# A change to a kernel

A Trainium2 kernel in Tile for eight cores. Each change is traced through the code before it is run; then its result is given, and at the end why.

## The inputs

From the reference program:

~~~python
D_MODEL = 1024
BATCH = 1
SEQ = 1024
DEPTH = 1
CHUNK = 64
N_META = 16
ATTN_HEADS = 8
ATTN_HEAD_DIM = 64
ATTN_WIDTH = ATTN_HEADS * ATTN_HEAD_DIM
Q_BLOCK = 128
SSM_WIDTH = 512
SSM_GROUP = 16
SSM_GROUPS = SSM_WIDTH // SSM_GROUP
SSM_STATE = 64
D_FF = 2816
CONV_WIDTH = 3
RMS_EPS = 1e-6
SPLITS = (ATTN_WIDTH, 2 * ATTN_WIDTH, 3 * ATTN_WIDTH, 3 * ATTN_WIDTH + ATTN_HEADS,
          3 * ATTN_WIDTH + ATTN_HEADS + SSM_WIDTH)
IN_WIDTH = 3 * ATTN_WIDTH + ATTN_HEADS + SSM_WIDTH + 2 * D_MODEL
kernel_name = "hybrid_fox_s5_convffn_meta"
_drawn_inputs = setup_float32
def setup_float32(seed: int = 0) -> dict:
    key = jax.random.key(0)
    ks = jax.random.split(key, 24)
    f32 = jnp.float32
    n = lambda k, shape, s: jax.random.normal(k, shape, f32) * s
    L = DEPTH
    log_dt = jax.random.uniform(ks[13], (L, SSM_GROUPS), f32, math.log(1e-3), math.log(1e-1))
    lam_im = jnp.broadcast_to(math.pi * jnp.arange(SSM_STATE, dtype=f32), (L, SSM_GROUPS, SSM_STATE))
    return {
        "x": jax.random.normal(ks[0], (BATCH, SEQ, D_MODEL), f32),
        "meta_tokens": n(ks[1], (N_META, D_MODEL), 1.0),
        "norm_mix_g": 1.0 + n(ks[2], (L, D_MODEL), 0.02),
        "w_in": n(ks[3], (L, D_MODEL, IN_WIDTH), D_MODEL ** -0.5),
        "b_forget": 2.0 + n(ks[4], (L, ATTN_HEADS), 0.5),
        "w_attn_out": n(ks[5], (L, ATTN_WIDTH, D_MODEL), ATTN_WIDTH ** -0.5),
        "ssm_lambda_re": -0.5 + n(ks[6], (L, SSM_GROUPS, SSM_STATE), 0.01),
        "ssm_lambda_im": lam_im + n(ks[7], (L, SSM_GROUPS, SSM_STATE), 0.01),
        "ssm_b_re": n(ks[8], (L, SSM_GROUPS, SSM_STATE, SSM_GROUP), (2 * SSM_GROUP) ** -0.5),
        "ssm_b_im": n(ks[9], (L, SSM_GROUPS, SSM_STATE, SSM_GROUP), (2 * SSM_GROUP) ** -0.5),
        "ssm_c_re": n(ks[10], (L, SSM_GROUPS, SSM_GROUP, SSM_STATE), SSM_STATE ** -0.5),
        "ssm_c_im": n(ks[11], (L, SSM_GROUPS, SSM_GROUP, SSM_STATE), SSM_STATE ** -0.5),
        "ssm_d": n(ks[12], (L, SSM_WIDTH), 1.0),
        "ssm_log_dt": log_dt,
        "w_glu": n(ks[14], (L, SSM_WIDTH, 2 * D_MODEL), SSM_WIDTH ** -0.5),
        "w_o": n(ks[15], (L, D_MODEL, D_MODEL), D_MODEL ** -0.5),
        "norm_ffn_g": 1.0 + n(ks[16], (L, D_MODEL), 0.02),
        "w_ffn_up": n(ks[17], (L, D_MODEL, 2 * D_FF), D_MODEL ** -0.5),
        "ffn_conv_w": n(ks[18], (L, CONV_WIDTH, 2 * D_FF), CONV_WIDTH ** -0.5),
        "ffn_conv_b": n(ks[19], (L, 2 * D_FF), 0.01),
        "w_ffn_down": n(ks[20], (L, D_FF, D_MODEL), D_FF ** -0.5),
        "norm_final_g": 1.0 + n(ks[21], (D_MODEL,), 0.02),
    }
def setup_float32(seed=0):
    import zlib
    import numpy as np
    out = dict(_drawn_inputs(seed))
    spreads = {}
    factors = {'norm_mix_g': 6.29,
     'ssm_lambda_re': 8.0,
     'ssm_lambda_im': 2.953,
     'ssm_b_re': 4.144,
     'ssm_b_im': 4.179,
     'ssm_c_re': 4.199,
     'ssm_c_im': 4.172,
     'ssm_log_dt': 3.037,
     'norm_ffn_g': 4.012,
     'ffn_conv_b': 8.0,
     'norm_final_g': 2.747}
    for name, (base, spread) in spreads.items():
        noise = np.random.default_rng([zlib.crc32(name.encode()), seed]).standard_normal(out[name].shape)
        drawn = base * np.exp(spread * noise) if base else spread * noise
        out[name] = __import__('jax').numpy.asarray(drawn.astype(out[name].dtype))
    for name, factor in factors.items():
        out[name] = (out[name] * factor).astype(out[name].dtype)
    return out
def setup_inputs():
    return {k: jnp.asarray(v).astype(jnp.bfloat16) for k, v in setup_float32(0).items()}
~~~

## The kernel

This version passes the check below.

~~~python
import math
from concourse import bass, mybir
from concourse.masks import make_identity
BF = mybir.dt.bfloat16
F32 = mybir.dt.float32
ACT = mybir.ActivationFunctionType
ALU = mybir.AluOpType
AX = mybir.AxisListType
D = 1024
L = 1040
NM = 16
KT = 8
CH4 = [(0, 272), (272, 256), (528, 256), (784, 256)]
NF = 22
NRING = 11
NRING2 = 11
EPS = 1e-6
MAGIC = 12582912.0
NEG = -1e30
TILES = [(128 * i, min(128, L - 128 * i)) for i in range(9)]
CH = [(0, 512), (512, 512), (1024, 16)]
R3 = [(0, 3), (3, 3), (6, 2)]
DEP = mybir.DependencyInfo(mybir.DependencyClass.Sync, mybir.DependencyReason.DATA)
def _ins(i):
    return getattr(i, 'ins', i)
def input_shard_spec():
    return {}
def kernel(tc, ins, outs):
    nc = tc.nc
    V, S, G, T, SY = nc.vector, nc.scalar, nc.gpsimd, nc.tensor, nc.sync
    pid = nc.partition_id()
    out = outs[0]
    from contextlib import ExitStack
    es = ExitStack()
    with es:
        sb = es.enter_context(tc.tile_pool(name="sb", bufs=1))
        cur = [sb]
        def tl(shape, dt, name, pool=None, **kw):
            return (pool or cur[0]).tile(shape, dt, name=name, **kw)
        kw = dict(allow_slow_non_contiguous=True)
        gx = tl([128, 2, 8, 130], BF, "gx")
        az = tl([128, 8, 130], BF, "az")
        xnT = tl([128, KT, L], BF, "xnT")
        def ovl(ap2, lo, n):
            a = ap2[:, lo : lo + n]
            return bass.AP(a.tensor, a.offset, [list(a.ap[0]), [128, 8], [1, n]])
        def a2a(dst, src, sem, acq):
            inc = cc.remote_dma_broadcast_einops(dst, src, remote_sem=sem, rearrange="R p S f -> S p R f")
            cc.wait_inc(sem, inc, acquire=[acq])
        ms = tc.manual_schedule()
        ms.__enter__()
        ident = tl([128, 128], BF, "ident")
        make_identity(nc, ident[:])
        ones_f = tl([128, 128], F32, "ones_f")
        V.memset(ones_f[:], 1.0)
        ones_b = tl([128, 128], BF, "ones_b")
        V.memset(ones_b[:], 1.0)
        tri = tl([128, 128], F32, "tri")
        G.affine_select(out=tri[:], in_=ones_f[:], pattern=[[1, 128]], compare_op=ALU.is_ge, fill=0.0, base=0, channel_multiplier=-1)
        zer = tl([128, 128], BF, "zer")
        V.memset(zer[:], 0.0)
        msk = tl([128, 128], BF, "msk")
        G.affine_select(out=msk[:], in_=zer[:], pattern=[[-1, 128]], compare_op=ALU.is_ge, fill=NEG, base=0, channel_multiplier=1)
        epsb = tl([128, 1], F32, "epsb")
        V.memset(epsb[:], EPS)
        idx = tl([128, 147], F32, "idx")
        G.iota(idx[:, 0:9], [[1, 9]], base=0, channel_multiplier=0, allow_small_or_imprecise_dtypes=True)
        G.iota(idx[:, 9:139], [[8, 130]], base=0, channel_multiplier=0, allow_small_or_imprecise_dtypes=True)
        G.iota(idx[:, 139:147], [[-1, 8]], base=7, channel_multiplier=0, allow_small_or_imprecise_dtypes=True)
        x = ins["x"][0]
        meta = ins["meta_tokens"]
        gmr = tl([8, 2, 128], BF, "gmr")
        S.dma_start(out=gmr[:, 0], in_=ins["norm_mix_g"].rearrange("o (k p) -> (o k) p", p=128))
        w_in = ins["w_in"][0].rearrange("(k p) n -> p k n", p=128)
        wall = tl([128, KT, 514], BF, "wall")
        V.memset(wall[:, :, 193:194], 0.0)
        SY.dma_start_transpose(out=xnT[:, :, 16:144], in_=x[0:128, :])
        SY.dma_start_transpose(out=xnT[:, :, 0:16], in_=meta[:, :])
        SY.dma_start_transpose(out=xnT[:, :, 144:272], in_=x[128:256, :])
        for lo, hi in ((256, 512), (512, 768), (768, 1024)):
            SY.dma_start_transpose(out=xnT[:, :, 16 + lo : 16 + hi], in_=x[lo:hi, :])
        for dst, base in ((0, 0), (64, 512), (128, 1024), (194, 1544)):
            S.dma_start(out=wall[:, :, dst : dst + 64], in_=w_in[:, :, bass.ds(pid * 64 + base, 64)])
        S.dma_start(out=wall[:, :, 192:193], in_=w_in[:, :, bass.ds(pid + 1536, 1)], **kw)
        lre = tl([128, 2], BF, "lre")
        lim = tl([128, 2], BF, "lim")
        ldt = tl([128, 2], BF, "ldt")
        bre = tl([128, 2, 16], BF, "bre")
        bim = tl([128, 2, 16], BF, "bim")
        cre = tl([32, 2, 64], BF, "cre")
        cim = tl([32, 2, 64], BF, "cim")
        g4 = bass.ds(pid * 4, 4)
        for h in range(2):
            src = ins["ssm_log_dt"][:, g4].rearrange("o (p g) -> o g p", g=2)[:, h, :]
            G.dma_start(out=ldt[64 * h : 64 * h + 64, :], in_=src.to_broadcast([64, 2]), **kw)
        G.dma_start(out=lre[:], in_=ins["ssm_lambda_re"][0, g4, :].rearrange("(p g) n -> (g n) p", g=2), **kw)
        G.dma_start(out=lim[:], in_=ins["ssm_lambda_im"][0, g4, :].rearrange("(p g) n -> (g n) p", g=2), **kw)
        G.dma_start(out=bre[:], in_=ins["ssm_b_re"][0, g4].rearrange("(p g) n c -> (g n) p c", g=2), **kw)
        G.dma_start(out=bim[:], in_=ins["ssm_b_im"][0, g4].rearrange("(p g) n c -> (g n) p c", g=2), **kw)
        for t, nm in ((cre, "ssm_c_re"), (cim, "ssm_c_im")):
            for p in range(2):
                src = ins[nm][0, bass.ds(pid * 4 + 2 * p, 2)].rearrange("g c n -> c g n")
                SY.dma_start(out=t[16 * p : 16 * p + 16], in_=src, **kw)
        bfg = tl([128, 1], BF, "bfg")
        SY.dma_start(out=bfg[:], in_=ins["b_forget"][:, bass.ds(pid, 1)].to_broadcast([128, 1]), **kw)
        dc1 = tl([32, 2], BF, "dc1")
        SY.dma_start(out=dc1[:], in_=ins["ssm_d"][0, bass.ds(pid * 64, 64)].rearrange("(p h) -> h p", p=2), **kw)
        for j in range(2):
            SY.dma_start(
                out=wall[:, :, 258 + 128 * j : 386 + 128 * j],
                in_=w_in[:, :, bass.ds(pid * 128 + 2056 + 1024 * j, 128)],
            )
        ms.__exit__(None, None, None)
        wat = tl([128, 4, D], BF, "wat")
        wgl = tl([128, 4, 2 * D], BF, "wgl")
        wo = tl([128, 8, D], BF, "wo")
        for h in range(2):
            SY.dma_start(out=wgl[:, 2 * h : 2 * h + 2], in_=ins["w_glu"][0, 256 * h : 256 * h + 256].rearrange("(k p) n -> p k n", p=128))
        SY.dma_start(out=wat[:], in_=ins["w_attn_out"][0].rearrange("(k p) n -> p k n", p=128))
        cvr = tl([44, 4, 128], BF, "cvr")
        SY.dma_start(out=cvr[:, 0:3], in_=ins["ffn_conv_w"][0].rearrange("j (f p) -> f j p", p=128))
        SY.dma_start(out=cvr[:, 3], in_=ins["ffn_conv_b"][0].rearrange("(f p) -> f p", p=128))
        SY.dma_start(out=gmr[:, 1], in_=ins["norm_ffn_g"].rearrange("o (k p) -> (o k) p", p=128))
        gl = tl([128, D], BF, "gl")
        SY.dma_start(out=gl[:], in_=ins["norm_final_g"].rearrange("(o d) -> o d", o=1).to_broadcast([128, D]), **kw)
        for h in range(2):
            SY.dma_start(out=wo[:, 4 * h : 4 * h + 4], in_=ins["w_o"][0, 512 * h : 512 * h + 512].rearrange("(k p) n -> p k n", p=128))
        rg = es.enter_context(tc.tile_pool(name="rg", bufs=NRING))
        w_up = ins["w_ffn_up"][0].rearrange("(k p) n -> p k n", p=128)
        sent = []
        def fetch(o, i):
            d = SY.dma_start(out=o, in_=i)
            if len(sent) >= 2:
                tc.add_manual_dep(_ins(d), _ins(sent[-2]).name, DEP)
            sent.append(d)
        order = []
        for g in range(NF // 2):
            order += [("u", g, 0), ("u", g, 1)] + ([("d", g - 1, 0)] if g else [])
        order.append(("d", NF // 2 - 1, 0))
        wt = {}
        def load(key, pool, name):
            kind, g, h = key
            w = wt[key] = pool.tile([128, 2048], BF, name=name)
            if kind == "u":
                fetch(w[:].rearrange("p (k n) -> p k n", k=KT), w_up[:, :, 2816 * h + 256 * g : 2816 * h + 256 * g + 256])
            else:
                fetch(w[:].rearrange("p (t n) -> p t n", t=2), ins["w_ffn_down"][0, 256 * g : 256 * g + 256, :].rearrange("(t p) n -> p t n", p=128))
        for key in order[0:NRING]:
            load(key, rg, "rg")
        psA = tc.tile_pool(name="psA", bufs=2, space=bass.MemoryType.PSUM)
        ps = psA.__enter__()
        def two():
            return ps.tile([128, 2, 512], F32, name="two")
        def one(dt=F32, w=512):
            return ps.tile([128, w], dt, name="one")
        def other(dt=F32, w=512):
            return ps.tile([128, w], dt, name="other")
        tm_cm = tc.tile_pool(name="tm", bufs=1)
        tm = tm_cm.__enter__()
        cur[0] = tm
        ms = tc.manual_schedule()
        ms.__enter__()
        def flat(t):
            return t[:].rearrange("a b c -> a (b c)")
        def bc(col, n):
            return col.unsqueeze(2).to_broadcast([col.shape[0], 2, n])
        NI = 147
        f2 = [128, 2]
        gmf = tl([128, KT, 2], BF, "gmf")
        lr, li, dt, aa, th, thn, u1, qa, qb, den, qre, qim = (
            tl(f2, F32, n) for n in "lr li dt aa th thn u1 qa qb den qre qim".split()
        )
        mag = tl([128, 2, NI], F32, "mag")
        ang = tl([128, 2, 2, NI], F32, "ang")
        angn = tl([128, 2, 2, NI], F32, "angn")
        sn = tl([128, 2, 2, NI], F32, "sn")
        sink = sn[:, 0, :, 9:139]
        cosk = sn[:, 1, :, 9:139]
        pw = tl([128, 2, 2, 17], F32, "pw")
        npw = tl([128, 2, 2, 17], F32, "npw")
        v1 = pw[:, 0, :, 1]
        bm = tl([128, 2, 2, 2, 16], F32, "bm")
        bmb = tl([128, 2, 2, 32], BF, "bmb")
        cm = tl([128, 2, 2, 2, 16], F32, "cm")
        tb = tl([128, 2, 2, 16], F32, "tb")
        cl = tl([128, 2, 2, 12, 32], BF, "cl")
        bv = tl([128, 2, 2, 8, 32], BF, "bv")
        tt1 = tl([128, 2, 9, 32], F32, "tt1")
        tt2 = tl([128, 2, 9, 32], F32, "tt2")
        q1 = tl([128, L], BF, "q1")
        k1 = tl([128, L], BF, "k1")
        q2 = tl([128, L], BF, "q2")
        k2 = tl([128, L], BF, "k2")
        rsB = tl([128, 1056], F32, "rsB")
        rsT = tl([32, 1056], F32, "rsT")
        rs = tl([128, 9], F32, "rs")
        va = tl([128, 9, 64], BF, "va")
        zf = tl([128, 9], F32, "zf")
        lf = tl([128, 9], F32, "lf")
        l1 = tl([128, 9], F32, "l1")
        bff = tl([128, 1], F32, "bff")
        rsU = tl([128, 260], F32, "rsU")
        ub = tl([128, 2, 260], BF, "ub")
        gt = tl([128, 2, L], BF, "gt")
        azs = tl([128, L], BF, "azs")
        w1 = tl([128, 2, 2, 2, 128], BF, "w1")
        w3 = tl([128, 2, 2, 128], BF, "w3")
        dcf = tl([128, 2], F32, "dcf")
        st = tl([128, 2, 2, 131], BF, "st")
        xs = tl([128, 2, 260], F32, "xs")
        ya, yb, sa, sbt = (tl([128, 2, 130], F32, n) for n in "ya yb sa sbt".split())
        m1, m2, m3, m4 = ang[:, 0, :, 0:130], ang[:, 1, :, 0:130], angn[:, 0, :, 0:130], angn[:, 1, :, 0:130]
        inc_ = tl([128, 10], F32, "inc_")
        ncum = tl([128, 9], F32, "ncum")
        sp = tl([128, 9, 3], BF, "sp")
        nm = tl([128, 10], F32, "nm")
        dmy = tl([128, 1], F32, "dmy")
        dena = tl([128, 10], F32, "dena")
        xlT = sb.tile([128, 8, 130], BF, name="xlT")
        for t, v in ((rs, 1.0), (zf, 0.0), (bm, 0.0), (cm, 0.0)):
            V.memset(t[:], v)
        V.memset(cl[:, :, :, 0:3, :], 0.0)
        V.memset(rsB[0:32, L:1056], 1.0)
        V.memset(inc_[:, 0:1], 0.0)
        V.memset(st[:, :, :, 0:1], 0.0)
        V.memset(q1[64:67, :], 1.0)
        def gain(eng, lo, hi):
            eng.tensor_tensor(wall[:, :, lo:hi], wall[:, :, lo:hi], gmf[:, :, 1:2].to_broadcast([128, KT, hi - lo]), ALU.mult)
        sqs = {}
        def square(c, eng):
            c0, n = CH4[c]
            sqs[c] = tm.tile([128, KT, 272], BF, name="sq", bufs=2)
            a = xnT[:, :, c0 : c0 + n]
            if eng is S:
                S.activation(sqs[c][:, :, 0:n], a, ACT.Square)
            else:
                V.tensor_tensor(sqs[c][:, :, 0:n], a, a, ALU.mult)
        pqs = []
        def proj(c):
            c0, n = CH4[c]
            if c % 2 == 0:
                pqs.append(two())
            pq = pqs[-1][:, c % 2, 0:n]
            for k in range(KT):
                T.matmul(pq, lhsT=wall[:, k, 0:128], rhs=xnT[:, k, c0 : c0 + n], start=(k == 0), stop=(k == KT - 1))
        def ssq(c):
            c0, n = CH4[c]
            pn = (one, other)[c % 2]()
            for k in range(KT):
                T.matmul(pn[:, 0:n], lhsT=ones_b[:], rhs=sqs[c][:, k, 0:n], start=(k == 0), stop=(k == KT - 1))
            S.activation(rsB[:, c0 : c0 + n], pn[:, 0:n], ACT.Abs_reciprocal_sqrt, scale=1.0 / D, bias=epsb[:])
        def rcol(c):
            c0, n = CH4[c]
            a, e = (c0 + 31) // 32 * 32, (c0 + n + 31) // 32 * 32
            if c == 3:
                e = 1024
                V.transpose(rsT[:, 1024:1056], rsB[0:32, 1024:1056])
            V.transpose(rsT[:, a:e], rsB[0:32, a:e])
        qks = {}
        def qmul(c):
            c0, n = CH4[c]
            qks[c] = tm.tile([128, 272], F32, name="qk", bufs=4)
            V.tensor_tensor(qks[c][:, 0:n], pqs[c // 2][:, c % 2, 0:n], rsB[:, c0 : c0 + n], ALU.mult)
        def qcopy(c):
            c0, n = CH4[c]
            S.copy(q1[0:64, c0 : c0 + n], qks[c][0:64, 0:n])
            S.copy(k2[0:64, c0 : c0 + n], qks[c][64:128, 0:n])
        def qsplit(c, eng):
            c0, n = CH4[c]
            sl = slice(c0, c0 + n)
            eng.tensor_tensor(q2[0:64, sl], qks[c][0:64, 0:n], q1[0:64, sl], ALU.subtract)
            eng.tensor_copy(k2[64:128, sl], k2[0:64, sl])
            eng.tensor_tensor(k2[64:128, sl], qks[c][64:128, 0:n], k2[64:128, sl], ALU.subtract)
            eng.tensor_copy(k1[0:64, sl], k2[0:64, sl])
            eng.tensor_copy(q2[64:128, sl], q1[0:64, sl])
        def cpx(dst, m, a, pa, b, pb):
            A = a.rearrange("z p h c -> z p (h c)").unsqueeze(2).to_broadcast([128, 2, m, 32])
            B = b.rearrange("z p h c -> z p (h c)").unsqueeze(2).to_broadcast([128, 2, m, 32])
            G.tensor_tensor(tt1[:, :, 0:m, :], A, pa.unsqueeze(3).to_broadcast([128, 2, m, 32]), ALU.mult)
            G.tensor_tensor(tt2[:, :, 0:m, :], B, pb.unsqueeze(3).to_broadcast([128, 2, m, 32]), ALU.mult)
            G.tensor_tensor(dst, tt1[:, :, 0:m, :], tt2[:, :, 0:m, :], ALU.add)
        gq = []
        def gate_mm(j, c):
            c0, n = CH4[c]
            pg = other()
            for k in range(KT):
                T.matmul(pg[:, 0:n], lhsT=wall[:, k, 258 + 128 * j : 386 + 128 * j], rhs=xnT[:, k, c0 : c0 + n], start=(k == 0), stop=(k == KT - 1))
            gq.append((j, c, pg))
        gss = {}
        def gate_mul(i):
            j, c, pg = gq[i]
            c0, n = CH4[c]
            gs = gss[i] = tm.tile([128, 272], F32, name="gs", bufs=2)
            V.tensor_tensor(gs[:, 0:n], pg[:, 0:n], rsB[:, c0 : c0 + n], ALU.mult)
        def gate_act(i):
            j, c, pg = gq[i]
            c0, n = CH4[c]
            S.activation(gt[:, j, c0 : c0 + n], gss[i][:, 0:n], ACT.Tanh, scale=0.5)
        pt = one(BF, 1024)
        T.transpose(pt[:, 0:8], gmr[:, 0], ident[0:8, 0:8])
        V.tensor_scalar(gmf[:, :, 0], pt[:, 0:8], 0.125, None, ALU.mult)
        V.tensor_copy(gmf[:, :, 1], pt[:, 0:8])
        S.activation(dt[:], ldt[:], ACT.Exp)
        wqk = wall[:, :, 0:128].rearrange("a k (h c) -> a k h c", h=2)
        V.tensor_tensor(wqk, wqk, gmf[:].unsqueeze(3).to_broadcast([128, KT, 2, 64]), ALU.mult)
        V.tensor_copy(lr[:], lre[:])
        V.tensor_copy(li[:], lim[:])
        V.tensor_tensor(aa[:], lr[:], dt[:], ALU.mult)
        V.scalar_tensor_tensor(th[:], li[:], 1.0 / (2.0 * math.pi), dt[:], ALU.mult, ALU.mult)
        V.tensor_scalar(thn[:], th[:], MAGIC, MAGIC, ALU.add, ALU.subtract)
        V.tensor_tensor(th[:], th[:], thn[:], ALU.subtract)
        for p in range(2):
            S.activation(mag[:, p, :], idx[:], ACT.Exp, scale=aa[:, p : p + 1])
        S.activation(dmy[:], epsb[:], ACT.Sin)
        square(0, V)
        proj(0)
        for p in range(2):
            for q in range(2):
                V.tensor_scalar(ang[:, q, p, :], idx[:], th[:, p : p + 1], 0.25 * q, ALU.mult, ALU.add)
        V.tensor_scalar(angn[:], ang[:], MAGIC, MAGIC, ALU.add, ALU.subtract)
        V.tensor_tensor(ang[:], ang[:], angn[:], ALU.subtract)
        S.activation(sn[:], ang[:], ACT.Sin, scale=6.283185)
        ssq(0)
        square(1, V)
        proj(1)
        V.tensor_tensor(qa[:], lr[:], lr[:], ALU.mult)
        V.tensor_tensor(qb[:], li[:], li[:], ALU.mult)
        V.tensor_tensor(den[:], qa[:], qb[:], ALU.add)
        V.reciprocal(den[:], den[:])
        gain(V, 128, 258)
        for q in range(2):
            G.tensor_tensor(pw[:, q, :, 0:9], mag[:, :, 0:9], sn[:, q, :, 0:9], ALU.mult)
            G.tensor_tensor(pw[:, q, :, 9:17], mag[:, :, 139:147], sn[:, q, :, 139:147], ALU.mult)
        G.tensor_scalar(npw[:], pw[:], -1.0, None, ALU.mult)
        for i in range(4):
            G.tensor_copy(dcf[32 * i : 32 * i + 32], dc1[:])
        G.memset(az[0:1, 0, 0:1], 0.0)
        cc_cm = tc.collective(replica_groups=[list(range(8))], sems=3, shared_outs=[gx[:], az[:]])
        cc = cc_cm.__enter__()
        sems = list(cc.sems)
        V.tensor_scalar(u1[:], pw[:, 1, :, 1], -1.0, None, ALU.add)
        V.tensor_tensor(qa[:], u1[:], lr[:], ALU.mult)
        V.tensor_tensor(qb[:], v1, li[:], ALU.mult)
        V.tensor_tensor(qa[:], qa[:], qb[:], ALU.add)
        V.tensor_tensor(qre[:], qa[:], den[:], ALU.mult)
        V.tensor_tensor(qb[:], u1[:], li[:], ALU.mult)
        V.tensor_tensor(qa[:], v1, lr[:], ALU.mult)
        V.tensor_tensor(qa[:], qa[:], qb[:], ALU.subtract)
        V.tensor_tensor(qim[:], qa[:], den[:], ALU.mult)
        for q, (b0, b1, op) in enumerate(((bre, bim, ALU.subtract), (bim, bre, ALU.add))):
            V.tensor_tensor(tb[:, 0], b0[:], bc(qre[:], 16), ALU.mult)
            V.tensor_tensor(tb[:, 1], b1[:], bc(qim[:], 16), ALU.mult)
            for h in range(2):
                hs = slice(64 * h, 64 * h + 64)
                V.tensor_tensor(bm[hs, q, :, h, :], tb[hs, 0], tb[hs, 1], op)
        square(2, S)
        ssq(1)
        square(3, V)
        proj(2)
        for q, t in enumerate((cre, cim)):
            pt = (one, other)[q](BF, 1024)
            T.transpose(pt[:, 0:32], t[:].rearrange("a g n -> a (g n)"), ident[0:32, 0:32])
            for h in range(2):
                hs = slice(64 * h, 64 * h + 64)
                (S.copy if q else V.tensor_copy)(cm[hs, q, :, h, :], pt[hs, 0:32].rearrange("a (p c) -> a p c", p=2))
        ssq(2)
        proj(3)
        ssq(3)
        S.activation(l1[:, 0:1], epsb[:], ACT.Softplus)
        cpx(bv[:, 0], 8, bm[:, 0], pw[:, 1, :, 9:17], bm[:, 1], npw[:, 0, :, 9:17])
        cpx(bv[:, 1], 8, bm[:, 0], pw[:, 0, :, 9:17], bm[:, 1], pw[:, 1, :, 9:17])
        pvs = []
        for t0, nt, mk in ((0, 5, one), (5, 4, other)):
            pv = mk()
            for i in range(t0, t0 + nt):
                p0, n = TILES[i]
                o = pv[0:n, 65 * (i - t0) : 65 * (i - t0) + 65]
                for k in range(KT):
                    T.matmul(o, lhsT=xnT[:, k, p0 : p0 + n], rhs=wall[:, k, 128:193], start=(k == 0), stop=(k == KT - 1))
            pvs.append((t0, nt, pv))
        vparts = []
        for t0, nt, pv in pvs:
            pvv = pv[:, 0 : 65 * nt].rearrange("a (c e) -> a c e", e=65)
            for n, a, b in ((128, 0, nt if t0 == 0 else 3),) + (((16, 3, 4),) if t0 else ()):
                vparts.append((n, pvv[0:n, a:b], slice(t0 + a, t0 + b), b - a))
        V.tensor_copy(bff[:], bfg[:])
        for c in range(4):
            rcol(c)
            qmul(c)
        for j in range(4):
            V.tensor_copy(rs[32 * j : 32 * j + 32, 0:8], rsT[:, 32 * j : 1024 : 128])
        V.tensor_copy(rs[0:16, 8:9], rsT[0:16, 1024:1025])
        for n, pz, ts, w in vparts:
            V.tensor_tensor(zf[0:n, ts], pz[:, :, 64], rs[0:n, ts], ALU.mult)
        V.tensor_scalar(zf[:], zf[:], bff[:], None, ALU.add)
        qcopy(0)
        S.activation(l1[:], zf[:], ACT.Softplus, scale=-1.0)
        for c in range(1, 4):
            qcopy(c)
        S.activation(dmy[:], epsb[:], ACT.Exp)
        gain(V, 258, 386)
        gain(G, 386, 514)
        cpx(cl[:, 0, :, 3:12, :], 9, cm[:, 0], pw[:, 1, :, 0:9], cm[:, 1], npw[:, 0, :, 0:9])
        qsplit(2, G)
        V.memset(zf[:], 0.0)
        V.tensor_scalar(zf[:, 0:8], l1[:, 0:8], -1.0, None, ALU.mult)
        V.tensor_scalar(zf[0:16, 8:9], l1[0:16, 8:9], -1.0, None, ALU.mult)
        qsplit(0, V)
        pu = ps.tile([128, 2, 512], F32, name="two")
        def umm(p):
            for k in range(KT):
                for j in range(4):
                    T.matmul(
                        pu[32 * j : 32 * j + 32, p, 0:260],
                        lhsT=wall[:, k, 194 + 32 * p : 226 + 32 * p],
                        rhs=xnT[:, k, j::4],
                        start=(k == 0),
                        stop=(k == KT - 1),
                        tile_position=(0, 32 * j),
                    )
        umm(0)
        pk = one()
        T.matmul(pk[:, 0:9], lhsT=tri[:], rhs=zf[:], start=True, stop=True)
        T.matmul(pk[:, 16:25], lhsT=ones_f[:], rhs=zf[:], start=True, stop=True)
        umm(1)
        V.tensor_tensor_scan(inc_[:, 1:10], ones_f[:, 0:9], pk[:, 16:25], 0.0, ALU.mult, ALU.add)
        V.scalar_tensor_tensor(ncum[:], inc_[:, 0:9], -1.0, pk[:, 0:9], ALU.mult, ALU.subtract)
        V.tensor_copy(sp[:, :, 0], ncum[:])
        for n, pz, ts, w in vparts[:1]:
            V.tensor_tensor(va[0:n, ts, :], pz[:, :, 0:64], rs[0:n, ts].unsqueeze(2).to_broadcast([n, w, 64]), ALU.mult)
        V.tensor_tensor(ncum[:], ncum[:], sp[:, :, 0], ALU.subtract)
        V.tensor_copy(sp[:, :, 1], ncum[:])
        for n, pz, ts, w in vparts[1:]:
            V.tensor_tensor(va[0:n, ts, :], pz[:, :, 0:64], rs[0:n, ts].unsqueeze(2).to_broadcast([n, w, 64]), ALU.mult)
        V.tensor_tensor(ncum[:], ncum[:], sp[:, :, 1], ALU.subtract)
        V.tensor_copy(sp[:, :, 2], ncum[:])
        for j in range(4):
            V.tensor_copy(rsU[32 * j : 32 * j + 32, :], rsB[32 * j : 32 * j + 32, j:L:4])
        V.tensor_tensor(ub[:], pu[:, 0:2, 0:260], rsU[:].unsqueeze(1).to_broadcast([128, 2, 260]), ALU.mult)
        V.tensor_copy(bmb[:].rearrange("a q p c -> a (q p c)"), bm[:].rearrange("a q p h c -> a (q p h c)"))
        gate_mm(0, 0)
        gate_mul(0)
        pr = two()
        px8 = one()
        prs = []
        for lo, tiles, o in ((0, range(0, 4), pr[:, 0]), (512, range(4, 8), pr[:, 1]), (1024, range(8, 9), px8[:])):
            for i in tiles:
                p0, n = TILES[i]
                T.matmul(o[64:67, p0 - lo : p0 - lo + n], lhsT=sp[0:n, i, :], rhs=ident[0:n, 0:n], start=True, stop=True)
            prs.append((lo, min(512, L - lo), o))
        for q, (lo, w, o) in enumerate(prs):
            S.copy(k1[64:67, lo : lo + w], o[64:67, 0:w])
        Ss, Ps, PTs, Os = {}, {}, {}, {}
        def scores(i):
            p0, n = TILES[i]
            w = p0 + n
            wt_ = min(w, 1024)
            pS = two()
            pX = None
            segs = [(flat(pS), c0, min(wt_, c0 + 512), 0) for c0 in range(0, wt_, 512)]
            if w > 1024:
                pX = other()
                segs.append((pX, 1024, w, 1024))
            qs = slice(p0, w)
            for pt_, c0, c1, off in segs:
                dg = c1 == w
                o = pt_[0:n, c0 - off : c1 - off]
                T.matmul(o, lhsT=q2[:, qs], rhs=k2[:, c0:c1], start=True, stop=False)
                T.matmul(o, lhsT=q1[0:67, qs], rhs=k1[0:67, c0:c1], start=False, stop=not dg)
                if dg:
                    T.matmul(pt_[0:n, p0 - off : w - off], lhsT=ident[0:n, 0:n], rhs=msk[0:n, 0:n], start=False, stop=True)
            Ss[i] = (pS, pX, n, w, wt_)
        def mx(i):
            pS, pX, n, w, wt_ = Ss[i]
            a = nm[0:n, i : i + 1]
            V.tensor_reduce(a, flat(pS)[0:n, 0:wt_], AX.X, ALU.max, negate=True)
            if pX is not None:
                V.tensor_reduce(nm[0:n, 9:10], pX[0:n, 0 : w - 1024], AX.X, ALU.max, negate=True)
                V.tensor_tensor(a, a, nm[0:n, 9:10], ALU.min)
        def ex(i):
            pS, pX, n, w, wt_ = Ss[i]
            a = nm[0:n, i : i + 1]
            P = Ps[i] = tm.tile([128, L], BF, name="P", bufs=3)
            S.activation(P[0:n, 0:wt_], flat(pS)[0:n, 0:wt_], ACT.Exp, bias=a, accum_out=dena[0:n, i : i + 1])
            if pX is not None:
                S.activation(P[0:n, 1024:w], pX[0:n, 0 : w - 1024], ACT.Exp, bias=a, accum_out=dena[0:n, 9:10])
        def rec(i):
            n, w = Ss[i][2], Ss[i][3]
            d = dena[0:n, i : i + 1]
            if w > 1024:
                V.tensor_tensor(d, d, dena[0:n, 9:10], ALU.add)
            V.reciprocal(d, d)
        def tr(i):
            n = TILES[i][1]
            pT = one(BF, 1024)
            for j in range(i + 1):
                k0, kn = TILES[j]
                T.transpose(pT[0:kn, n * j : n * j + n], Ps[i][0:n, k0 : k0 + kn], ident[0:n, 0:n])
            PT = PTs[i] = tm.tile([128, 1024], BF, name="PT", bufs=3)
            nb = min(i + 1, 8)
            S.copy(PT[:, 0 : n * nb], pT[:, 0 : n * nb])
            if i == 8:
                S.copy(PT[0:16, 128:144], pT[0:16, 128:144])
        def pv_(i):
            p0, n = TILES[i]
            pO = other()
            for j in range(i + 1):
                kn = TILES[j][1]
                T.matmul(pO[0:n, 0:64], lhsT=PTs[i][0:kn, n * j : n * j + n], rhs=va[0:kn, j, :], start=(j == 0), stop=(j == i))
            rec(i)
            Os[i] = tm.tile([128, 64], BF, name="ao", bufs=3)
            V.tensor_scalar(Os[i][0:n, :], pO[0:n, 0:64], dena[0:n, i : i + 1], None, ALU.mult)
        def tr2(i):
            p0, n = TILES[i]
            pO = other(BF, 1024)
            T.transpose(pO[0:64, 0:n], Os[i][0:n, :], ident[0:n, 0:n])
            V.tensor_copy(azs[0:64, p0 : p0 + n], pO[0:64, 0:n])
        def s5_w1():
            pt = one(BF, 1024)
            for q in range(2):
                for p in range(2):
                    for b in range(2):
                        o = 128 * (4 * q + 2 * p + b)
                        T.transpose(pt[:, o : o + 128], bv[:, q, p, 4 * b : 4 * b + 4, :].rearrange("a s c -> a (s c)"), ident[:])
            S.copy(w1[:].rearrange("a q p b m -> a (q p b m)"), pt[:])
        def s5_px():
            px = two()
            for q in range(2):
                for p in range(2):
                    for b in range(2):
                        T.matmul(px[:, q, 130 * p : 130 * p + 130], lhsT=w1[:, q, p, b, :], rhs=ub[:, p, b::2], start=(b == 0), stop=(b == 1))
            S.copy(xs[:], px[:, :, 0:260])
            xre = xs[:, 0].rearrange("a (p k) -> a p k", p=2)
            xim = xs[:, 1].rearrange("a (p k) -> a p k", p=2)
            G.tensor_tensor(m1[:], xre, cosk, ALU.mult)
            G.tensor_tensor(m2[:], xim, sink, ALU.mult)
            G.tensor_tensor(ya[:], m1[:], m2[:], ALU.add)
            V.tensor_tensor(m3[:], xim, cosk, ALU.mult)
            V.tensor_tensor(m4[:], xre, sink, ALU.mult)
            V.tensor_tensor(yb[:], m3[:], m4[:], ALU.subtract)
        def s5_scan():
            for p in range(2):
                rho = mag[:, p, 8:9].to_broadcast([128, 130])
                V.tensor_tensor_scan(sa[:, p, :], rho, ya[:, p, :], 0.0, ALU.mult, ALU.add)
                V.tensor_tensor_scan(sbt[:, p, :], rho, yb[:, p, :], 0.0, ALU.mult, ALU.add)
            G.tensor_tensor(m1[:], sa[:], cosk, ALU.mult)
            G.tensor_tensor(m2[:], sbt[:], sink, ALU.mult)
            G.tensor_tensor(st[:, 0, :, 1:131], m1[:], m2[:], ALU.subtract)
            V.tensor_tensor(m3[:], sa[:], sink, ALU.mult)
            V.tensor_tensor(m4[:], sbt[:], cosk, ALU.mult)
            V.tensor_tensor(st[:, 1, :, 1:131], m3[:], m4[:], ALU.add)
        def s5_w3():
            p3 = other()
            for p in range(2):
                for d in range(2):
                    o = 128 * (2 * p + d)
                    for q in range(2):
                        for i in range(4):
                            m0 = 3 + 4 * d - i
                            T.matmul(
                                p3[32 * i : 32 * i + 32, o : o + 128],
                                lhsT=bmb[:, q, p, :],
                                rhs=cl[:, q, p, m0 : m0 + 4, :].rearrange("a s c -> a (s c)"),
                                start=(q == 0),
                                stop=(q == 1),
                                tile_position=(0, 32 * i),
                            )
            for p in range(2):
                V.scalar_tensor_tensor(w3[:, p, 0, :], ident[:], dcf[:, p : p + 1], p3[:, 256 * p : 256 * p + 128], ALU.mult, ALU.add)
                S.copy(w3[:, p, 1, :], p3[:, 256 * p + 128 : 256 * p + 256])
        def s5_y():
            pys = []
            for b3, nq, mk in ((0, 3, one), (3, 3, other), (6, 2, one)):
                py = mk()
                for qi in range(b3, b3 + nq):
                    b, j = qi // 4, qi % 4
                    js = slice(32 * j, 32 * j + 32)
                    for q in range(2):
                        for p in range(2):
                            T.matmul(
                                py[64 + 32 * p : 96 + 32 * p, 130 * (qi - b3) : 130 * (qi - b3) + 130],
                                lhsT=cl[:, q, p, 4 + 4 * b + j, :], rhs=st[:, q, p, 0:130], start=(q == 0), stop=False, tile_position=(0, 64 + 32 * p),
                            )
                    for b2 in range(b + 1):
                        for p in range(2):
                            T.matmul(
                                py[64 + 32 * p : 96 + 32 * p, 130 * (qi - b3) : 130 * (qi - b3) + 130],
                                lhsT=w3[:, p, b - b2, js], rhs=ub[:, p, b2::2], start=False, stop=(b2 == b), tile_position=(0, 64 + 32 * p),
                            )
                V.tensor_copy(rsB[64:128, 130 * b3 : 130 * (b3 + nq)], py[64:128, 0 : 130 * nq])
        NT = 9
        ok = lambda i: 0 <= i < NT
        gates = [(0, 2), (0, 3), (1, 0), (1, 1), (1, 2), (1, 3)]
        s5_w1()
        s5_px()
        qsplit(1, V)
        scores(0)
        mx(0)
        gate_act(0)
        scores(1)
        mx(1)
        ex(0)
        gate_mm(0, 1)
        gate_mul(1)
        gate_act(1)
        cpx(cl[:, 1, :, 3:12, :], 9, cm[:, 0], npw[:, 0, :, 0:9], cm[:, 1], npw[:, 1, :, 0:9])
        qsplit(3, G)
        for t in range(NT + 3):
            if 0 < t < NT:
                ex(t)
            if t == 8:
                S.activation(dmy[:], epsb[:], ACT.Gelu_apprx_tanh)
            if t >= 1 and ok(t + 1):
                scores(t + 1)
                mx(t + 1)
            if ok(t - 1):
                tr(t - 1)
            if ok(t - 2):
                pv_(t - 2)
            if ok(t - 3):
                tr2(t - 3)
            if t < 6:
                gate_mm(*gates[t])
                gate_mul(t + 2)
                gate_act(t + 2)
            if t == 1:
                s5_scan()
                G.tensor_copy(xlT[:], xnT[:, :, bass.ds(pid * 128 + 14, 130)])
            if t == 3:
                s5_w3()
            if t == 6:
                s5_y()
                inc = 0
                for j in range(2):
                    inc += cc.remote_dma_broadcast_einops(gx[:, j], ovl(gt[:, j], 14, 130), remote_sem=sems[0], rearrange="R p S f -> S p R f")
                cc.wait_inc(sems[0], inc, acquire=[gx[:]])
            if t == 8:
                S.activation(azs[64:128, :].rearrange("a (k q) -> a q k", q=8), rsB[64:128, 0:L].rearrange("a (q k) -> a q k", q=8), ACT.Gelu_apprx_tanh)
        a2a(az[0:64], ovl(azs[0:64, :], 14, 130), sems[2], az[0:64])
        a2a(az[64:128], ovl(azs[64:128, :], 14, 130), sems[1], az[64:128])
        cc_cm.__exit__(None, None, None)
        ms.__exit__(None, None, None)
        tm_cm.__exit__(None, None, None)
        psA.__exit__(None, None, None)
        cur[0] = es.enter_context(tc.tile_pool(name="lt", bufs=1, reuse_waits="tile"))
        fp = es.enter_context(tc.tile_pool(name="fp", bufs=3, reuse_waits="tile"))
        psB = es.enter_context(tc.tile_pool(name="psB", bufs=6, space=bass.MemoryType.PSUM, reuse_waits="tile"))
        def one(dt=F32, w=512):
            return psB.tile([128, w], dt, name="o")
        r2p = es.enter_context(tc.tile_pool(name="r2", bufs=NRING2, reuse_waits="tile"))
        cvf = tl([128, 4, 44], F32, "cvf")
        gff = tl([128, KT], F32, "gff")
        pt = one(BF, 1024)
        for j in range(4):
            T.transpose(pt[:, 44 * j : 44 * j + 44], cvr[:, j], ident[0:44, 0:44])
        T.transpose(pt[:, 176:184], gmr[:, 1], ident[0:8, 0:8])
        V.tensor_copy(cvf[:], pt[:, 0:176].rearrange("a (j f) -> a j f", j=4))
        V.tensor_copy(gff[:], pt[:, 176:184])
        aa2 = tl([128, 4, 130], BF, "aa2")
        zz2 = tl([128, 4, 130], BF, "zz2")
        for h in range(2):
            V.tensor_copy(zz2[64 * h : 64 * h + 64], az[64:128, h::2, :])
        for h in range(2):
            got = V.tensor_copy(aa2[64 * h : 64 * h + 64], az[0:64, h::2, :])
        sent = [got, got]
        for key in order[NRING : NRING + NRING2]:
            load(key, r2p, "r2")
        for key in order[NRING + NRING2 :]:
            load(key, rg, "rg")
        mg = tl([128, 8, 130], BF, "mg")
        for m in range(8):
            pb = one()
            for half in range(2):
                for r in range(4):
                    c0 = D * half + 128 * m
                    T.matmul(pb[:, 130 + 130 * half : 260 + 130 * half], lhsT=wgl[:, r, c0 : c0 + 128], rhs=zz2[:, r, :], start=(r == 0), stop=(r == 3))
            for r in range(4):
                T.matmul(pb[:, 0:130], lhsT=wat[:, r, 128 * m : 128 * m + 128], rhs=aa2[:, r, :], start=(r == 0), stop=(r == 3))
            t3 = fp.tile([128, 130], BF, name="t3")
            ta = fp.tile([128, 130], F32, name="ta")
            tb2 = fp.tile([128, 130], F32, name="tb2")
            S.activation(t3[:], pb[:, 260:390], ACT.Tanh, scale=0.5)
            V.scalar_tensor_tensor(tb2[:], t3[:], 1.0, pb[:, 130:260], ALU.add, ALU.mult)
            V.scalar_tensor_tensor(ta[:], gx[:, 0, m, :], 1.0, pb[:, 0:130], ALU.add, ALU.mult)
            V.scalar_tensor_tensor(tb2[:], gx[:, 1, m, :], 1.0, tb2[:], ALU.add, ALU.mult)
            V.scalar_tensor_tensor(mg[:, m, :], tb2[:], 0.5, ta[:], ALU.mult, ALU.add)
        dm = tl([128, 4], F32, "dm")
        S.activation(dm[:, 0:1], t3[:, 0:1], ACT.Abs_reciprocal_sqrt, scale=0.0, bias=epsb[:])
        h2 = tl([128, 8, 130], F32, "h2")
        sq = tl([128, 8, 130], BF, "sq2")
        for m in range(8):
            pb = one()
            for k in range(KT):
                T.matmul(pb[:, 0:130], lhsT=wo[:, k, 128 * m : 128 * m + 128], rhs=mg[:, k, :], start=(k == 0), stop=(k == KT - 1))
            V.scalar_tensor_tensor(h2[:, m, :], pb[:, 0:130], 0.5, xlT[:, m, :], ALU.mult, ALU.add)
            S.activation(sq[:, m, :], h2[:, m, :], ACT.Square)
        pn = one()
        for k in range(KT):
            T.matmul(pn[:, 0:130], lhsT=ones_b[:], rhs=sq[:, k, :], start=(k == 0), stop=(k == KT - 1))
        r2 = tl([128, 130], F32, "r2")
        S.activation(r2[:], pn[:, 0:130], ACT.Abs_reciprocal_sqrt, scale=1.0 / D, bias=epsb[:])
        xn2 = tl([128, 8, 130], BF, "xn2")
        for k in range(KT):
            V.scalar_tensor_tensor(xn2[:, k, :], h2[:, k, :], gff[:, k : k + 1], r2[:], ALU.mult, ALU.mult)
        S.activation(dm[:, 1:2], r2[:, 0:1], ACT.Silu)
        hhi = tl([128, 8, 128], BF, "hhi")
        hlo = tl([128, 8, 128], BF, "hlo")
        G.tensor_copy(hhi[:], h2[:, :, 2:130])
        G.tensor_tensor(hlo[:], h2[:, :, 2:130], hhi[:], ALU.subtract)
        og = wo
        cc = es.enter_context(tc.collective(replica_groups=[list(range(8))], sems=1, shared_outs=[og[:]]))
        sems = list(cc.sems)
        py = psB.tile([128, 2, 512], F32, name="py", bufs=1)
        at = tl([128, NF, 128], BF, "at")
        def up(f):
            rv, rt = (wt["u", f // 2, h][:].rearrange("p (k n) -> p k n", k=KT) for h in range(2))
            cs = slice(128 * (f % 2), 128 * (f % 2) + 128)
            pb = one()
            cv = []
            for h, w in ((0, rv), (1, rt)):
                o = pb[:, 130 * h : 130 * h + 130]
                for k in range(KT):
                    T.matmul(o, lhsT=w[:, k, cs], rhs=xn2[:, k, :], start=(k == 0), stop=(k == KT - 1))
                fi = 22 * h + f
                c = fp.tile([128, 128], F32, name=f"cv{h}")
                S.activation(c[:], o[:, 2:130], ACT.Identity, scale=cvf[:, 2, fi : fi + 1], bias=cvf[:, 3, fi : fi + 1])
                V.scalar_tensor_tensor(c[:], o[:, 1:129], cvf[:, 1, fi : fi + 1], c[:], ALU.mult, ALU.add)
                V.scalar_tensor_tensor(c[:], o[:, 0:128], cvf[:, 0, fi : fi + 1], c[:], ALU.mult, ALU.add)
                cv.append(c)
            sg = fp.tile([128, 128], F32, name="sg")
            S.activation(sg[:], cv[1][:], ACT.Silu)
            V.tensor_tensor(at[:, f], sg[:], cv[0][:], ALU.mult)
            if f == NF - 1:
                S.activation(dm[:, 2:3], sg[:, 0:1], ACT.Abs_reciprocal_sqrt, scale=0.0, bias=epsb[:])
        def down(f):
            rw = wt["d", f // 2, 0][:].rearrange("p (t n) -> p t n", t=2)
            for c in range(2):
                T.matmul(py[:, c, :], lhsT=at[:, f], rhs=rw[:, f % 2, 512 * c : 512 * c + 512], start=False, stop=(f == NF - 1))
        for m in range(8):
            o = py[:, m // 4, 128 * (m % 4) : 128 * (m % 4) + 128]
            T.matmul(o, lhsT=hhi[:, m, :], rhs=ident[:], start=(m % 4 == 0), stop=False)
            T.matmul(o, lhsT=hlo[:, m, :], rhs=ident[:], start=False, stop=False)
        for f in range(NF):
            up(f)
            if f >= 3:
                down(f - 3)
        for f in range(NF - 3, NF):
            down(f)
        fs = tl([128, 2], F32, "fs")
        fj = tl([128, 512], BF, "fj")
        for c in range(2):
            S.activation(fj[:], py[:, c, :], ACT.Square, accum_out=fs[:, c : c + 1])
        fr = tl([128, 1], F32, "fr")
        V.tensor_tensor(fr[:], fs[:, 0:1], fs[:, 1:2], ALU.add)
        S.activation(fr[:], fr[:], ACT.Abs_reciprocal_sqrt, scale=1.0 / D, bias=epsb[:])
        fo = tl([128, D], BF, "fo")
        for c in range(2):
            V.scalar_tensor_tensor(fo[:, 512 * c : 512 * c + 512], py[:, c, :], fr[:], gl[:, 512 * c : 512 * c + 512], ALU.mult, ALU.mult)
        inc = cc.remote_dma_broadcast_einops(og[:], fo[:], remote_sem=sems[0], repeat="R p f -> S p R f")
        cc.wait_inc(sems[0], inc, acquire=[og[:]])
        SY.dma_start(out=out[0].rearrange("(r p) d -> p r d", p=128), in_=og[:])
~~~

## The check

Each version is built for the chip and then run in the instruction-level simulator with its race detector on. The run must end, and the outputs must be finite and agree with the reference within bounds. A version can fail by a data race, a semaphore race, a deadlock, NaN or inf, wrong values, a read of memory that it has not written, or a refusal by the build. The simulator fills memory that was never written with NaN and refuses most reads of bytes that still belong to an earlier tile. Tile gives a tile its slot at its first write; tiles of one tag take their slots in the order in which the code first writes them, while other ready work may be reordered; a deadlock over slots is found when the kernel is built.

## Change 1, to the kernel above

~~~diff
--- before.py
+++ after.py
@@ -206,6 +206,7 @@
         w1 = tl([128, 2, 2, 2, 128], BF, "w1")
         w3 = tl([128, 2, 2, 128], BF, "w3")
         dcf = tl([128, 2], F32, "dcf")
+        dgm = tl([128, 2, 128], BF, "dgm")
         st = tl([128, 2, 2, 131], BF, "st")
         xs = tl([128, 2, 260], F32, "xs")
         ya, yb, sa, sbt = (tl([128, 2, 130], F32, n) for n in "ya yb sa sbt".split())
@@ -282,7 +283,7 @@
         gq = []
         def gate_mm(j, c):
             c0, n = CH4[c]
-            pg = other()
+            pg = one()
             for k in range(KT):
                 T.matmul(pg[:, 0:n], lhsT=wall[:, k, 258 + 128 * j : 386 + 128 * j], rhs=xnT[:, k, c0 : c0 + n], start=(k == 0), stop=(k == KT - 1))
             gq.append((j, c, pg))
@@ -334,6 +335,8 @@
         G.tensor_scalar(npw[:], pw[:], -1.0, None, ALU.mult)
         for i in range(4):
             G.tensor_copy(dcf[32 * i : 32 * i + 32], dc1[:])
+        for p in range(2):
+            G.tensor_scalar(dgm[:, p], ident[:], dcf[:, p : p + 1], None, ALU.mult)
         G.memset(az[0:1, 0, 0:1], 0.0)
         cc_cm = tc.collective(replica_groups=[list(range(8))], sems=3, shared_outs=[gx[:], az[:]])
         cc = cc_cm.__enter__()
@@ -438,8 +441,13 @@
             V.tensor_copy(rsU[32 * j : 32 * j + 32, :], rsB[32 * j : 32 * j + 32, j:L:4])
         V.tensor_tensor(ub[:], pu[:, 0:2, 0:260], rsU[:].unsqueeze(1).to_broadcast([128, 2, 260]), ALU.mult)
         V.tensor_copy(bmb[:].rearrange("a q p c -> a (q p c)"), bm[:].rearrange("a q p h c -> a (q p h c)"))
-        gate_mm(0, 0)
-        gate_mul(0)
+        pt = one(BF, 1024)
+        for q in range(2):
+            for p in range(2):
+                for b in range(2):
+                    o = 128 * (4 * q + 2 * p + b)
+                    T.transpose(pt[:, o : o + 128], bv[:, q, p, 4 * b : 4 * b + 4, :].rearrange("a s c -> a (s c)"), ident[:])
+        S.copy(w1[:].rearrange("a q p b m -> a (q p b m)"), pt[:])
         pr = two()
         px8 = one()
         prs = []
@@ -515,21 +523,14 @@
             pO = other(BF, 1024)
             T.transpose(pO[0:64, 0:n], Os[i][0:n, :], ident[0:n, 0:n])
             V.tensor_copy(azs[0:64, p0 : p0 + n], pO[0:64, 0:n])
-        def s5_w1():
-            pt = one(BF, 1024)
+        def s5_px():
             for q in range(2):
+                px = other()
                 for p in range(2):
                     for b in range(2):
-                        o = 128 * (4 * q + 2 * p + b)
-                        T.transpose(pt[:, o : o + 128], bv[:, q, p, 4 * b : 4 * b + 4, :].rearrange("a s c -> a (s c)"), ident[:])
-            S.copy(w1[:].rearrange("a q p b m -> a (q p b m)"), pt[:])
-        def s5_px():
-            px = two()
-            for q in range(2):
-                for p in range(2):
-                    for b in range(2):
-                        T.matmul(px[:, q, 130 * p : 130 * p + 130], lhsT=w1[:, q, p, b, :], rhs=ub[:, p, b::2], start=(b == 0), stop=(b == 1))
-            S.copy(xs[:], px[:, :, 0:260])
+                        T.matmul(px[:, 130 * p : 130 * p + 130], lhsT=w1[:, q, p, b, :], rhs=ub[:, p, b::2], start=(b == 0), stop=(b == 1))
+                S.copy(xs[:, q], px[:, 0:260])
+        def s5_rot1():
             xre = xs[:, 0].rearrange("a (p k) -> a p k", p=2)
             xim = xs[:, 1].rearrange("a (p k) -> a p k", p=2)
             G.tensor_tensor(m1[:], xre, cosk, ALU.mult)
@@ -554,6 +555,8 @@
             for p in range(2):
                 for d in range(2):
                     o = 128 * (2 * p + d)
+                    if d == 0:
+                        T.matmul(p3[:, o : o + 128], lhsT=ident[:], rhs=dgm[:, p, :], start=True, stop=False)
                     for q in range(2):
                         for i in range(4):
                             m0 = 3 + 4 * d - i
@@ -561,17 +564,16 @@
                                 p3[32 * i : 32 * i + 32, o : o + 128],
                                 lhsT=bmb[:, q, p, :],
                                 rhs=cl[:, q, p, m0 : m0 + 4, :].rearrange("a s c -> a (s c)"),
-                                start=(q == 0),
+                                start=(q == 0 and d == 1),
                                 stop=(q == 1),
                                 tile_position=(0, 32 * i),
                             )
-            for p in range(2):
-                V.scalar_tensor_tensor(w3[:, p, 0, :], ident[:], dcf[:, p : p + 1], p3[:, 256 * p : 256 * p + 128], ALU.mult, ALU.add)
-                S.copy(w3[:, p, 1, :], p3[:, 256 * p + 128 : 256 * p + 256])
-        def s5_y():
-            pys = []
-            for b3, nq, mk in ((0, 3, one), (3, 3, other), (6, 2, one)):
-                py = mk()
+            S.copy(w3[:].rearrange("a p d c -> a (p d c)"), p3[:])
+        yraw = []
+        def s5_y(b3, nq):
+                if not yraw:
+                    yraw.append(tm.tile([128, 1088], F32, name="sq", bufs=2))
+                py = other()
                 for qi in range(b3, b3 + nq):
                     b, j = qi // 4, qi % 4
                     js = slice(32 * j, 32 * j + 32)
@@ -587,55 +589,62 @@
                                 py[64 + 32 * p : 96 + 32 * p, 130 * (qi - b3) : 130 * (qi - b3) + 130],
                                 lhsT=w3[:, p, b - b2, js], rhs=ub[:, p, b2::2], start=False, stop=(b2 == b), tile_position=(0, 64 + 32 * p),
                             )
-                V.tensor_copy(rsB[64:128, 130 * b3 : 130 * (b3 + nq)], py[64:128, 0 : 130 * nq])
+                return lambda: V.tensor_copy(yraw[0][64:128, 130 * b3 : 130 * (b3 + nq)], py[64:128, 0 : 130 * nq])
         NT = 9
         ok = lambda i: 0 <= i < NT
         gates = [(0, 2), (0, 3), (1, 0), (1, 1), (1, 2), (1, 3)]
-        s5_w1()
-        s5_px()
-        qsplit(1, V)
-        scores(0)
-        mx(0)
-        gate_act(0)
+        seq = [1, 2, 3, 4, 5, 6, 7, 8, 0]
+        def at(f, t):
+            if 0 <= t < NT:
+                f(seq[t])
+        gate_mm(0, 0)
         scores(1)
         mx(1)
-        ex(0)
+        ex(1)
+        s5_px()
+        gate_mul(0)
+        qsplit(1, V)
+        scores(2)
+        mx(2)
         gate_mm(0, 1)
-        gate_mul(1)
-        gate_act(1)
+        gate_act(0)
+        s5_rot1()
         cpx(cl[:, 1, :, 3:12, :], 9, cm[:, 0], npw[:, 0, :, 0:9], cm[:, 1], npw[:, 1, :, 0:9])
         qsplit(3, G)
+        late = []
         for t in range(NT + 3):
-            if 0 < t < NT:
-                ex(t)
+            if t > 0:
+                at(ex, t)
             if t == 8:
                 S.activation(dmy[:], epsb[:], ACT.Gelu_apprx_tanh)
-            if t >= 1 and ok(t + 1):
-                scores(t + 1)
-                mx(t + 1)
-            if ok(t - 1):
-                tr(t - 1)
-            if ok(t - 2):
-                pv_(t - 2)
-            if ok(t - 3):
-                tr2(t - 3)
+            if t > 0:
+                at(scores, t + 1)
+                at(mx, t + 1)
+            for f in late:
+                f()
+            late = []
+            at(tr, t - 1)
+            at(pv_, t - 2)
+            at(tr2, t - 3)
+            if t < 7:
+                gate_mul(t + 1)
+                gate_act(t + 1)
             if t < 6:
                 gate_mm(*gates[t])
-                gate_mul(t + 2)
-                gate_act(t + 2)
             if t == 1:
                 s5_scan()
                 G.tensor_copy(xlT[:], xnT[:, :, bass.ds(pid * 128 + 14, 130)])
             if t == 3:
                 s5_w3()
-            if t == 6:
-                s5_y()
+            if 4 <= t < 7:
+                late.append(s5_y(*R3[t - 4]))
+            if t == 7:
                 inc = 0
                 for j in range(2):
                     inc += cc.remote_dma_broadcast_einops(gx[:, j], ovl(gt[:, j], 14, 130), remote_sem=sems[0], rearrange="R p S f -> S p R f")
                 cc.wait_inc(sems[0], inc, acquire=[gx[:]])
             if t == 8:
-                S.activation(azs[64:128, :].rearrange("a (k q) -> a q k", q=8), rsB[64:128, 0:L].rearrange("a (q k) -> a q k", q=8), ACT.Gelu_apprx_tanh)
+                S.activation(azs[64:128, :].rearrange("a (k q) -> a q k", q=8), yraw[0][64:128, 0:L].rearrange("a (q k) -> a q k", q=8), ACT.Gelu_apprx_tanh)
         a2a(az[0:64], ovl(azs[0:64, :], 14, 130), sems[2], az[0:64])
         a2a(az[64:128], ovl(azs[64:128, :], 14, 130), sems[1], az[64:128])
         cc_cm.__exit__(None, None, None)
~~~

### Trace

1. The diff, in order.
 - `dgm` [128,2,128] BF is added to `tm`: 512 B per partition.
 - `gate_mm` takes its PSUM bank from tag `one` instead of `other`.
 - G writes `dgm[:, p]` from `ident` and `dcf`, before `cc` opens.
 - The `w1` transposes and copy move ahead of `pr`; `gate_mm(0, 0)` and `gate_mul(0)` move down.
 - `s5_px` uses two `other` banks instead of one `two`; its rotation becomes `s5_rot1`.
 - `s5_w3` adds the D term by matmul; one S copy fills `w3`.
 - `s5_y` is cut in three, its PSUM copy deferred through `late`; the target is `yraw` on tag `sq`, not `rsB`.
 - Attention runs in `seq` order, tile 0 last; gate multiplies lag one trip; the `gx` send moves to t=7.

2. Space. Is there room for `dgm`? Padding each tile to 32 B: `sb` with `xlT` 81216, `rg` 11×4096 = 45056, old `tm` 85920 (its tags `sq` 8704, `qk` 4352, `gs` 2176, `P` 6240, `PT` 6144, `ao` 384 included). That is 212192, and 212704 with `dgm`. The Trainium skill's SBUF page gives 224 KiB less 16 KiB of scratch, about 208 KiB. It fits by about 100 B. `yraw` is 1088×4 = 4352 B, exactly the old `sq` size 8×272×2, under the same name and `bufs=2`, so it adds nothing.

3. `dgm`. Who writes `dcf` before it is read? Four G copies from `dc1` directly above, all 128 partitions; Tile orders the cross-core read. Operands are SBUF, the scalar is [128,1] F32, legal on G. `ssm_d` is bf16, so `ident * d` is exact in bf16.

4. `s5_w3` accumulation. Does a start flag destroy another partial sum? p=0,d=0: the `ident`×`dgm` matmul with `start=True` covers columns 0–127 in four quadrants, clears the bank's bits and sets those columns. The q=0 and q=1 tile matmuls have `start=(q == 0 and d == 1)` false, so they add. p=0,d=1: at q=0 each i clears its quadrant and writes 128–255; columns 0–127 are finished, and by the Trainium skill's PSUM page clearing affects bits, not data. q=1 adds. p=1 repeats at 256 and 384. `ident.T @ dgm` is diag(d), the old term. Offset 128·(2p+d) is the flat order of `w3`, so the single copy is right.

5. `w1` and `s5_px`. `bv` was written by both G `cpx` calls earlier. Eight transposes fill 1024 bf16, one bank; S copies it. `px[:, 130*p : ...]` for p=0,1 fills 0–259; the p=1 start comes after p=0 finished. `xs[:, q]` takes 260 columns for each q. `s5_rot1` follows both copies.

6. Tag `one`, two slots. `pvs[0]` and `pk` are live; both have their last V reads (`va`, `ncum`) before `pt` is written. `pt` is freed by the `w1` copy, `px8` by the `k1` copy. `pg0` is freed by `gate_mul(0)` before `gate_mm(0, 1)`. Trip t=1: `pg2` live, `pT` second and freed by its S copy; `gate_mul(2)` frees `pg2`; then `pg3`. t=5: `gate_mul(6)`, then `gate_mm` gives `gq[7]`; t=6: `gate_mul(7)`. Never more than two.

7. Tag `other`. `pvs[1]` is freed before `px`. t=3: `pv_`, `tr2` and `p3` are each freed in the same trip. t=4 leaves `py`; t=5 runs `late` before its own `pv_`. t=6: `scores(8)` takes `pX` while `py` of t=5 is live: two. `late` frees `py`; `pv_` uses that slot, then frees it with the `Os` multiply. Does `tr2` at t=6 then need `pX`, which only `ex(8)` at t=7 frees? A strict rotation would close a cycle: `tr2` waits for `ex(8)`, S sits at `gate_act(7)`, which waits for `gate_mul(7)` behind the `azs` copy on V. But slots come from a free pool at first write, and the `pv_` slot is already released. The new `py` at t=6 also fits beside `pX`. At t=7 `ex(8)` and `late` free both.

8. Tag `two`. `pu` is freed by `ub`, `pr` by the `k1` copies. `scores(1)` is consumed by `ex(1)` at once; from t=1 on, `ex(t)` precedes `scores(t+1)`. At most two live.

9. Attention order. `scores(1)` needs columns 0–255, inside chunk 0 (0–271), split on V before. `scores(2)` needs up to 383, and `qsplit(1, V)` is issued before it; chunks 2 and 3 are issued on G before the loop. Index ends: `ex(seq[8]) = ex(0)` at t=8, `tr(0)` at t=9, `pv_(0)` at t=10, `tr2(0)` at t=11, the loop's last trip. Tile 8: `ex` at t=7 writes `dena` column 9, `rec(8)` reads it at t=9. Query tiles share no running state.

10. `s5_y`. `R3` is (0,3),(3,3),(6,2): columns 0–389, 390–779, 780–1039, at t=4,5,6, copied at t=5,6,7. The Gelu at t=8 reads `yraw[0][64:128, 0:1040]`, all written, and only those rows. The four earlier `sq` tiles had their last read in `ssq`. `st` comes from t=1, `w3` from t=3, `cl[:, 1]` from the `cpx` before the loop. `gate_mul(7)` at t=6 reads `rsB` on all its partitions, and nothing overwrites it now.

11. Gates and send. `gate_act(7)` at t=6 finishes `gt`; the `gx` send is at t=7 with the same `sems[0]` and `inc` sum. `gs` has two slots and each is read before the next is written.

12. Names. `at` is first a function, later the tile `at`; the loop ends before the rebinding, and `up` and `down` run after it. The deferred lambda closes over its own call's `py`, `b3` and `nq`.

13. Weighing. No fault stands. The riskiest new access is `other` at t=6 with `pX` held across the trip, closed by the `Os` multiply freeing the `pv_` slot before `tr2`; next is the margin of about 100 B. The forecast is a pass.

Verdict before the run: it passes the check (chance of passing: 86 in 100).

### Result

The version passed the check.

## Why change 1 passed

A near version deadlocked:

~~~text
concourse.bass_interp.DeadlockException: Deadlock detected!
Tile other_1044 (needed by I-1045, InstMatmult from kernel.py::517) is waiting for a slot of tag 'other' (without tag= or offset=, a tile's tag is its name) of pool 'psA' (bufs=2); all of that tag's slots are held by other_1023, other_997.
If the tiles on a line above must be live at the same time, raise bufs= for their tag or give some of them another tag.
Core 0, ins I-1046, InstMatmult from kernel.py::517 deadlocked waiting for instruction I-1045, InstMatmult from kernel.py::517 to start in instruction I-1046
[cut]
~~~

From that version to this one:

~~~diff
--- before.py
+++ after.py
@@ -556,4 +556,6 @@
                 for d in range(2):
                     o = 128 * (2 * p + d)
+                    if d == 0:
+                        T.matmul(p3[:, o : o + 128], lhsT=ident[:], rhs=dgm[:, p, :], start=True, stop=False)
                     for q in range(2):
                         for i in range(4):
@@ -563,9 +565,8 @@
                                 lhsT=bmb[:, q, p, :],
                                 rhs=cl[:, q, p, m0 : m0 + 4, :].rearrange("a s c -> a (s c)"),
-                                start=(q == 0),
-                                stop=(q == 1 and d == 1),
+                                start=(q == 0 and d == 1),
+                                stop=(q == 1),
                                 tile_position=(0, 32 * i),
                             )
-                T.matmul(p3[:, 256 * p : 256 * p + 128], lhsT=ident[:], rhs=dgm[:, p, :], start=False, stop=True)
             S.copy(w3[:].rearrange("a p d c -> a (p d c)"), p3[:])
         yraw = []
@@ -620,4 +621,7 @@
                 at(scores, t + 1)
                 at(mx, t + 1)
+            for f in late:
+                f()
+            late = []
             at(tr, t - 1)
             at(pv_, t - 2)
@@ -628,7 +632,4 @@
             if t < 6:
                 gate_mm(*gates[t])
-            for f in late:
-                f()
-            late = []
             if t == 1:
                 s5_scan()
~~~

The tightest place is trip t=6, on the two slots of tag 'other'. `py` from t=5 is still live when `at(scores, t + 1)` runs `scores(8)`, whose w is 1040, so `pX` takes the second slot. `at(pv_, t - 2)` then needs a bank. The line that supplies it is `for f in late:` / `f()`, placed before `at(tr, t - 1)`: its V copy into `yraw` is the last read of `py`. The `pv_` bank then goes to `tr2` and to the new `py`.

The near version ran that loop after the trip's `gate_mm`. The copy of `py` stood on V behind the `Os` multiply, which waits for the `pv_` matmul. `ex(8)`, the last reader of `pX`, is issued at t=7 on S behind `gate_act(7)`, and that waits for `gate_mul(7)`, also behind the multiply on V. The message has this shape: a matmul at kernel.py::517 needs other_1044 while other_1023 and other_997 hold both slots. Counting back from the change's hunk header, 517 is the `T.matmul` of `pv_`; the holders are `py` of t=5 (other_997) and `pX` (other_1023). The numbers fit one running count over tiles and instructions: after 997 the code issues 22 matmuls, `P`, one activation and `two`, and then `pX` is 1023.

The message gives the two slots; Tile releases a slot only after every access to its tile.

The first two hunks of that diff mend a separate fault, which the deadlock hid. In the near version the D term's matmul came after the d=1 matmuls with `start=True` had cleared the bank's bits. By the rule that step 4 uses, it would have overwritten columns 256·p to 256·p+127 of `p3` instead of adding to them.

On a chip. No chip run of this version is shown, and a pass in the simulator leaves that open.

The trace in hindsight. The forecast was right. Step 7 decided it: it found both slots held at t=6, named "`late` frees `py`; `pv_` uses that slot", and followed the same S and V chain that the near version met. Step 13 puts its weight on the later link, the `Os` multiply before `tr2`. The space sum recounts to 81216, 45056 and 85920, then 212704 with `dgm`, which leaves about 100 B. The pass settles the doubts over that fit and the slot counts, and in the simulator the one over the added D term. No step rested on left-out lines.

To carry over. When a PSUM tile's copy-out is deferred to a later trip, count the live tiles of its tag at every allocation in that trip. Check that the copy stands, on its engine's queue, ahead of any instruction that waits, itself or through another engine, for a slot of that tag that only this copy or work behind that instruction can free.
